# A change to a kernel

A Trainium2 kernel in Tile. Each change is traced through the code before it is run; then its result is given, and at the end why.

## The inputs

From the reference program:

~~~python
D_MODEL = 1024
BATCH = 1
SEQ = 1024
DEPTH = 1
GLA_HEADS = 4
GLA_DK = D_MODEL // 2
GLA_DV = D_MODEL
GLA_HK = GLA_DK // GLA_HEADS
GLA_HV = GLA_DV // GLA_HEADS
GLA_RANK = 16
GLA_TAU = 16.0
GLA_CHUNK = 64
SB_HEADS = 8
SB_WIDTH = D_MODEL
SB_HD = SB_WIDTH // SB_HEADS
SB_BLOCK = 128
N_BRANCH = 2
EPS = 1e-6
SPLIT_SIZES = [GLA_DK, GLA_DK, GLA_DV, GLA_DV, GLA_RANK,
               SB_WIDTH, SB_WIDTH, SB_WIDTH, SB_WIDTH, N_BRANCH * D_MODEL]
SPLIT_IDX = [int(v) for v in np.cumsum(SPLIT_SIZES)[:-1]]
IN_COLS = int(sum(SPLIT_SIZES))
kernel_name = "gla_stickbreaking_gated_hybrid"
_drawn_inputs = setup_inputs
def setup_inputs(seed: int = 0) -> dict:
    key = jax.random.key(seed)
    ks = jax.random.split(key, 12)
    f = jnp.float32
    x = jax.random.normal(ks[0], (BATCH, SEQ, D_MODEL), f)
    norm_g = 1.0 + 0.02 * jax.random.normal(ks[1], (D_MODEL,), f)
    w_in = jax.random.normal(ks[2], (D_MODEL, IN_COLS), f) * D_MODEL ** -0.5
    w_dec_up = jax.random.normal(ks[3], (GLA_RANK, GLA_DK), f) * GLA_RANK ** -0.5
    b_dec = 0.1 * jax.random.normal(ks[4], (GLA_DK,), f)
    gla_norm_g = 1.0 + 0.02 * jax.random.normal(ks[5], (GLA_HV,), f)
    w_pa = jax.random.normal(ks[6], (GLA_DV, D_MODEL), f) * GLA_DV ** -0.5
    w_pb = jax.random.normal(ks[7], (SB_WIDTH, D_MODEL), f) * SB_WIDTH ** -0.5
    b_gate = 0.01 * jax.random.normal(ks[8], (N_BRANCH * D_MODEL,), f)
    w_o = jax.random.normal(ks[9], (D_MODEL, D_MODEL), f) * D_MODEL ** -0.5
    final_g = 1.0 + 0.02 * jax.random.normal(ks[10], (D_MODEL,), f)
    return {"x": x, "norm_g": norm_g, "w_in": w_in, "w_dec_up": w_dec_up, "b_dec": b_dec,
            "gla_norm_g": gla_norm_g, "w_pa": w_pa, "w_pb": w_pb, "b_gate": b_gate,
            "w_o": w_o, "final_g": final_g}
def setup_inputs(seed=0):
    import zlib
    import numpy as np
    out = dict(_drawn_inputs(seed))
    spreads = {}
    factors = {'norm_g': 3.724, 'b_dec': 4.247, 'gla_norm_g': 23.771, 'b_gate': 27.805, 'final_g': 8.518}
    for name, (base, spread) in spreads.items():
        noise = np.random.default_rng([zlib.crc32(name.encode()), seed]).standard_normal(out[name].shape)
        drawn = base * np.exp(spread * noise) if base else spread * noise
        out[name] = __import__('jax').numpy.asarray(drawn.astype(out[name].dtype))
    for name, factor in factors.items():
        out[name] = (out[name] * factor).astype(out[name].dtype)
    return out
~~~

## The kernel

This version passes the check below. Parts that the changes do not touch are left out, as marked.

~~~python
import math
from contextlib import ExitStack
import concourse.bass as bass
import concourse.tile as tile
from concourse import mybir
from concourse._compat import with_exitstack
from concourse.masks import make_identity
F32 = mybir.dt.float32
F32R = mybir.dt.float32r
AF = mybir.ActivationFunctionType
ALU = mybir.AluOpType
PSUM = bass.MemoryType.PSUM
P = 128
T = 1024
D = 1024
KB = D // P
NT = T // P
HALF = 512
EPS = 1e-6
GLA_H = 4
SB_H = 8
DV = 256
CH = 64
NCH = T // CH
TAU = 16.0
RANK = 16
C_GQ, C_GK, C_GV, C_GG, C_GR = 0, 512, 1024, 2048, 3072
C_SQ, C_SK, C_SV, C_SG, C_MA, C_MB = 3088, 4112, 5136, 6160, 7184, 8208
# ... lines 29 to 35 stand in the diff
    def __init__(self, items):
        self.items = list(items)
    def run(self, n=None):
        while self.items and (n is None or n > 0 or not self.items[0][1]):
            f, unit = self.items.pop(0)
            f()
            if unit and n is not None:
                n -= 1
class Pairs:
    def __init__(self, jobs, late):
        self.jobs = [j() for j in jobs]
        self.late = late
        self.at = 0
        self.first = [j["load"] for j in self.jobs[:2]] + self.jobs[0]["split"][:3]
    def run(self, n=None, mid=(), post=()):
        while self.at < 7 * len(self.jobs) and (n is None or n > 0):
            i, u = divmod(self.at, 7)
            nxt = self.jobs[i + 1] if i + 1 < len(self.jobs) else None
            if u == 0:
                self.jobs[i]["split"][3]()
            elif nxt and u in (2, 4, 6):
                nxt["split"][u // 2 - 1]()
            if u == 1 and i + 2 < len(self.jobs):
                self.jobs[i + 2]["load"]()
            for fn, arg in mid:
                fn(arg)
            due = self.late.pop(0) if self.late else None
            self.jobs[i]["unit"](u)
            for fn, arg in post:
                fn(arg)
            if due:
                due()
            self.at += 1
            if n is not None:
                n -= 1
@with_exitstack
def hybrid_layer(ctx: ExitStack, tc: tile.TileContext, x, norm_g, w_in, w_up, b_dec,
                 gla_g, w_pa, w_pb, b_gate, w_o, final_g, out):
    nc = tc.nc
    x2 = x[0]
    o2 = out[0]
    inv_sqrt = 1.0 / math.sqrt(P)
    edge = ctx.enter_context(tc.tile_pool(name="edge", bufs=1, side="right"))
    edge.tile([P, EDGE // 4], F32, tag="edge", name="edge")
    const = ctx.enter_context(tc.tile_pool(name="const", bufs=1))
    dram = ctx.enter_context(tc.tile_pool(name="dram", bufs=1, space=bass.MemoryType.DRAM))
    ps = ctx.enter_context(tc.tile_pool(name="ps", bufs=2, space=PSUM))
    sw = ctx.enter_context(tc.tile_pool(name="sw", bufs=3, reuse_waits="tile"))
    ev = ctx.enter_context(tc.tile_pool(name="ev", bufs=5, reuse_waits="tile"))
# ... lines 85 to 102 left out
    d_s = {nm: dram_set("s" + nm, 2, [P, 2, HALF]) for nm in ("S3", "A22")}
# ... lines 104 to 126 left out
        return sw.tile([P, KB, DV], F32, tag="raw", name="raw", bufs=2)
    def w_tile(s):
        return sw.tile([P, KB, P], F32R, tag="w" + s, name="w" + s)
    def load_w(w, c0, eng=nc.vector, raw=None):
        raw = raw_tile()[:, :, 0:P] if raw is None else raw
# ... lines 132 to 136 left out
        raw = raw_tile()
# ... lines 138 to 170 left out
    def rstd_of(ssq, inv_n, r):
        nc.vector.tensor_scalar(r, ssq, inv_n, EPS, op0=ALU.mult, op1=ALU.add)
        nc.gpsimd.tensor_tensor(r, r, nhalf, op=ALU.pow)
    def pair_job(w, c0, evict, before=None):
# ... lines 175 to 179 left out
            tt = sw.tile([P, 4, 4, P], F32, tag="tt", name="tt", bufs=1)
# ... lines 181 to 196 left out
        splits = [lambda: two(("B11", "B21"), t["b"][:, :, 0]), lambda: two(("T2", "T1"), t["tt"][:, 0:2]),
                  b22, lambda: two(("T3", "T4"), t["tt"][:, 2:4])]
# ... lines 199 to 209 left out
        def unit(u):
            if before:
                before(u)
            if u == 0:
                product("x", "B11", "A11", first=True)
# ... lines 215 to 218 left out
            elif u == 2:
                product("x", "T2", "S2")
                keep("s2", "x")
            elif u == 3:
                product("z", "T1", "S1", first=True)
                keep("s5", "z")
            elif u == 4:
                product("x", "T3", "S3")
                evict(1, 1, t["x"], t["s5"])
            elif u == 5:
                product("z", "B22", "S4")
                evict(1, 0, t["z"], t["s2"])
            else:
                product("x", "T4", "A22")
# ... lines 233 to 240 left out
        return ev.tile([P, 2, HALF], F32R, tag="o", name="o", bufs=3)
# ... lines 242 to 252 left out
    def slot(i, shape, name, dt=F32):
# ... lines 254 to 259 left out
    comb = {"A11": hq[0, 0], "A12": hq[0, 1], "A22": hq[1, 1]}
# ... lines 261 to 263 left out
    vend = const.tile([P, SB_H, NT], F32, tag="vend", name="vend")
# ... lines 265 to 270 left out
    VPRODUCTS = [("A11", "B11"), ("A12", "B21"), ("A22", "T4"), ("S1", "T1"), ("S2", "T2"), ("S4", "B22"), ("S3", "T3")]
# ... lines 272 to 274 left out
            t = sw.tile([P, 4, 4, P], F32, tag="tt", name="vq", bufs=1).rearrange("p a b c -> p (a b c)")
# ... lines 276 to 290 left out
    def vq_sum(nm):
        x1, x2_, where = {"T1": ("B12", "B11", "B11"), "T2": ("B22", "T1", None), "T4": ("B21", "T2", "B21"),
                          "T3": ("B22", "B12", "B12")}[nm]
        dst = vq[where] if where else vq_tile(nm)
        nc.vector.tensor_sub(dst, vq[x1], vq[x2_])
        vq[nm] = dst
# ... lines 297 to 314 left out
    with tc.tile_pool(name="p0", bufs=3, reuse_waits="tile") as p0:
# ... lines 316 to 323 left out
        nc.sync.dma_start(gb, norm_g.partition_broadcast(P))
# ... lines 325 to 341 left out
        def norm_b(tb, g=None):
            out_, in_, gain = ((xss[tb], xts[tb], gb) if g is None else
                               (by_parity(a)[:, g] for a in (xss[tb], xts[tb], gb)))
            nc.vector.scalar_tensor_tensor(out_, in_, rs[tb], gain, op0=ALU.mult, op1=ALU.mult)
# ... lines 346 to 418 left out
    def qk_pair(c0, i, dst):
        def evict(J, n, bank, add):
# ... lines 421 to 423 left out
            nc.sync.dma_start(dst[2 * i + J][:, :, half(n)], o.bitcast(F32))
        return pair_job(w_in, c0 + i * DV, evict)
    def gqk_pair(c0, i, scale, d_e, dst):
        es = {}
        def before(u):
            if u in (0, 3, 4, 5):
                J, n = {0: (0, 0), 3: (1, 1), 4: (1, 0), 5: (0, 1)}[u]
                es[J, n] = ev.tile([P, HALF], F32, tag="f", name="f")
                nc.sync.dma_start(es[J, n], d_e[2 * i + J][:, half(n)])
        def evict(J, n, bank, add):
            h, e = 2 * i + J, es.pop((J, n))
            nc.vector.scalar_tensor_tensor(e, total(bank, add), scale, e, op0=ALU.mult, op1=ALU.mult)
            nc.sync.dma_start(dst[h][:, half(n)], e)
        return pair_job(w_in, c0 + i * DV, evict, before)
    def silu(v, dst):
        o = stage().bitcast(F32)
        nc.scalar.activation(o[:, 0], v, AF.Sigmoid)
        nc.vector.tensor_mul(o[:, 1], v, o[:, 0])
        nc.sync.dma_start(dst, o[:, 1])
    def gg_pair(h):
        return pair_job(w_in, C_GG + h * DV,
                        lambda J, n, bank, add: silu(total(bank, add), d_gg[h][:, J, half(n)]))
    def merge_pair(c0, i, dst):
        def evict(J, n, bank, add):
            if add is None:
                add = ev.tile([P, HALF], F32, tag="f", name="f")
                nc.scalar.activation(add, bank, AF.Copy)
            else:
                total(bank, add)
            nc.sync.dma_start(dst[2 * i + J][:, half(n)], add)
        return pair_job(w_in, c0 + i * DV, evict)
    def sg_pair(i):
        return pair_job(w_in, C_SG + i * DV,
                        lambda J, n, bank, add: silu(total(bank, add), d_sg[2 * i + J][:, half(n)]))
    def sv_pair(i):
        held = []
        def evict(J, n, bank, add):
            if add is None:
                add = ev.tile([P, HALF], F32, tag="f", name="f")
                nc.scalar.activation(add, bank, AF.Copy)
            else:
                total(bank, add)
            h = 2 * i + J
            nc.vector.tensor_copy(vend[:, h, 4 * n:4 * n + 4], add[:, P - 1:HALF:P])
            held.append((J, n, h, add))
            if (J, n) != (1, 1):
                while held:
                    diff(*held.pop())
# ... lines 472 to 481 stand in the diff
                    nc.tensor.transpose(pt[:, b * P:(b + 1) * P], d[:, b * P:(b + 1) * P], ident)
                o = stage()
                split(pt, o[:, 0], o[:, 1])
                for e in range(2):
                    nc.sync.dma_start(d_v[h][:, 4 * n:4 * n + 4, e],
                                      o[:, e].bitcast(F32).rearrange("p (b c) -> p b c", c=P))
            late.append(turn)
        return pair_job(w_in, C_SV + i * DV, evict)
    def gla_qk(i):
        return [gqk_pair(C_GQ, i, inv_sqrt, d_e1, d_gq), gqk_pair(C_GK, i, 1.0, d_e2, d_gk)]
    late = []
    pairs = Pairs([merge_pair(C_MA, i, d_ga) for i in range(3)] +
                  gla_qk(0) + [gg_pair(0), gg_pair(1)] + gla_qk(1) + [gg_pair(2), gg_pair(3)] +
                  [f for i in range(4) for f in (qk_pair(C_SQ, i, d_q), qk_pair(C_SK, i, d_k))] +
                  [sg_pair(i) for i in range(3)] + [merge_pair(C_MB, i, d_gb) for i in range(4)] +
                  [sv_pair(i) for i in range(4)] + [merge_pair(C_MA, 3, d_ga)], late)
    s1 = slot(6, [P, 4 * HALF], "s1").rearrange("p (t c) -> p t c", t=4)
    DEST = {"S1": (2, 4), "S2": (0, 1), "S4": (6, 7), "S3": (3, 5)}
    def h_sum(nm, t):
        a11, a12, a21, a22 = (wh[n, g, t] for n, g in ((0, 0), (0, 1), (1, 0), (1, 1)))
        if nm == "S1":
            nc.vector.tensor_add(a22, a21, a22)
        elif nm == "S2":
            nc.vector.tensor_sub(a22, a22, a11)
        elif nm == "S4":
            nc.vector.tensor_sub(a12, a12, a22)
        else:
            wh["S3", t] = ev.tile([P, HALF], F32, tag="f", name="f").rearrange("p (j c) -> p j c", c=P)
            nc.vector.tensor_sub(wh["S3", t], a11, a21)
    def h_split(nm, t):
        if nm not in comb:
            comb[nm] = tuple((a21b if i < 2 else sp).tile([P, 4, HALF], F32R, tag=SLOTS[i], name=nm, bufs=1)
                             for i in DEST[nm])
        src = {"S1": lambda: wh[1, 1, t], "S2": lambda: wh[1, 1, t], "S3": lambda: wh["S3", t],
               "S4": lambda: wh[0, 1, t]}[nm]()
        split(src, *(a[:, :, t * P:(t + 1) * P] for a in comb[nm]))
    def v_put(n, J, t, c):
        nc.sync.dma_start(d_gv[:, 4 * n + t, DV + J * VH:DV + (J + 1) * VH], c)
    vx = [ps.tile([P, HALF], F32, tag=tag, name="vx")[:, 0:VH] for tag in ("tr", "tr", "z", "z")]
    vy, keep4 = {}, {}
    def v_bank(u, t):
        if u in (0, 4, 6):
            return vx[t]
        if u != 5:
            vy[t] = (ps.tile([P, HALF], F32, tag="av", name="vy", bufs=1) if t == 3 else
                     ps.tile([P, HALF], F32, tag="pp", name="pp", bufs=3))[:, 0:VH]
        return vy[t]
    def v_item(u, jp, t, bank):
# ... lines 530 to 558 left out
    def stack(dst, src, rows):
        for r0, part in zip((0, 32, 64), rows):
            if part == "h":
                nc.scalar.activation(dst[r0:r0 + RANK], src, AF.Copy)
        r0 = 32 * rows.index("l")
        nc.vector.tensor_sub(dst[r0:r0 + RANK], src, dst[0:RANK].bitcast(F32))
# ... lines 565 to 568 left out
    def at(k, fn, *args):
        due[k].append((fn, args))
    for k, nm in ((0, "T1"), (1, "T2"), (6, "T4"), (17, "T3")):
# ... lines 572 to 575 left out
    for nm, ks, ls in (("S1", (3, 3, 4, 8), (10, 10, 15, 16)), ("S2", (19, 19, 20, 21), (23, 23, 24, 26)),
                       ("S4", (27, 27, 28, 29), (30, 30, 31, 32)), ("S3", (34, 34, 35, 36), (38, 38, 39, 40))):
# ... lines 578 to 585 left out
    for k, fn in zip((40, 46, 49, 53, 55), pairs.first):
        at(k, fn)
# ... lines 588 to 590 left out
    for k in range(60):
# ... lines 592 to 599 left out
        for fn, args in due[k]:
            fn(*args)
# ... lines 602 to 625 left out
    def decay_b(h):
        nc.scalar.activation(E[h], E[h], AF.Exp, scale=-1.0)
    def decay_c(h):
        nc.scalar.activation(E[h], E[h], AF.Ln, bias=1.0)
    def decay_d(h):
        nc.vector.scalar_tensor_tensor(E[h], U[h], 0.0, E[h], op0=ALU.min, op1=ALU.subtract)
    def decay_e(h):
        nc.vector.tensor_tensor_scan(U[h], rmask, E[h], 0.0, op0=ALU.mult, op1=ALU.add)
    def decay_f(h):
        nc.scalar.activation(E[h], U[h], AF.Exp, scale=1.0 / TAU)
        nc.scalar.activation(U[h], U[h], AF.Exp, scale=-1.0 / TAU)
# ... lines 637 to 642 left out
    for h, at, mids in ((0, (1, 2, 3, 4, 5, 5, 6, 7, 8), True), (2, (13, 14, 15, 16, 17, 16, 18, 21, 23), False)):
        for i, fn, h_ in ((0, logit, h), (1, logit, h + 1), (1, decay_a, h), (2, decay_b, h), (2, decay_a, h + 1),
                          (3, decay_b, h + 1), (3, decay_c, h), (4, decay_c, h + 1)):
            djobs[at[i]][0].append((fn, h_))
# ... lines 647 to 652 left out
    TSUMS = ((0, 1, 0), (1, 3, 1), (3, 3, 0), (2, 2, 3))
# ... lines 654 to 660 left out
    def tp_sum(j, i):
        dst, x1, x2_ = TSUMS[i]
        nc.vector.tensor_sub(tp[j][:, dst], tp[j][:, x1], tp[j][:, x2_])
# ... lines 664 to 673 left out
    for k, jobs in enumerate(djobs):
        pairs.run(1, *jobs)
        for fn, args in pjobs.get(k, ()):
            fn(*args)
# ... lines 678 to 693 left out
    def t_sum(k, i):
        dst, x1, x2_ = TSUMS[i]
        nc.vector.tensor_sub(wt[k][:, dst], wt[k][:, x1], wt[k][:, x2_])
    def t_store(k, i):
        nc.sync.dma_start((d_tp[:, 3] if k == 8 else d_t[k])[:, 2 * i:2 * i + 2], wt[k][:, 2 * i:2 * i + 2])
    tjobs = [[] for _ in range(GLA_AT - len(djobs))]
    for k in range(9):
        at = max(0, 4 * k - 1)
# ... lines 702 to 706 left out
    for jobs in tjobs:
        pairs.run(1)
        for fn, args in jobs:
            fn(*args)
# ... lines 711 to 723 left out
    def split2(src, shape, tag, bufs=2):
# ... lines 725 to 777 left out
    def mm3(dst, a, b, start=True, stop=True):
        nc.tensor.matmul(dst, a[0], b[0], start=start, stop=False)
        nc.tensor.matmul(dst, a[0], b[1], start=False, stop=False)
        nc.tensor.matmul(dst, a[1], b[0], start=False, stop=stop)
    def gl_out(h, b):
        t, st_ = gblk[h, b], gh[h]
        if b + 1 < NT:
            pu = ps.tile([P, HALF], F32, tag="z", name="pu")
            mm3(pu[:, 0:DV], t["kn"], t["v"])
        po = ps.tile([P, HALF], F32, tag="av", name="po", bufs=1)
        mm3(po[:, 0:DV], t["am"], t["v"], stop=b == 0)
        if b:
            mm3(po[:, 0:DV], t["qs"], st_["Ss"], start=False)
        if b == 0:
            S = st_["S"] = gv.tile([P, DV], F32, tag="S", name="S", bufs=1)
            nc.vector.tensor_copy(S, pu[:, 0:DV])
        elif b + 1 < NT:
            S = st_["S"]
            nc.vector.scalar_tensor_tensor(S, S, st_["fac"][:, 2, b, 0:1], pu[:, 0:DV],
                                           op0=ALU.mult, op1=ALU.add)
        if b + 1 < NT:
            st_["Ss"] = split2(S, [P, DV], "Ss", 1)
        on = t["on"] = gv.tile([P, DV], F32, tag="on", name="on", bufs=1)
        ssq = gv.tile([P, 1], F32, tag="ssq", name="ssq")
        nc.scalar.activation(on, po[:, 0:DV], AF.Square, accum_out=ssq)
        r = gv.tile([P, 1], F32, tag="r", name="r")
        rstd_of(ssq, 1.0 / DV, r)
        nc.vector.tensor_scalar(on, po[:, 0:DV], r, None, op0=ALU.mult)
    def gl_gate(h, b):
        t = gblk[h, b]
        pt = ps.tile([P, HALF], F32, tag="tr", name="tr")
        for j in range(2):
            js = slice(j * P, (j + 1) * P)
            nc.tensor.transpose(pt[:, js], t["on"][:, js], ident)
        for j in range(2):
            js = slice(j * P, (j + 1) * P)
            nc.vector.scalar_tensor_tensor(t["g"][:, j], pt[:, js], vcol[:, 20 + j:21 + j], t["g"][:, j],
                                           op0=ALU.mult, op1=ALU.mult)
        o = stage()[:, :, 0:DV].rearrange("p s (e c) -> p s e c", e=2)
        split(t["g"], o[:, 0], o[:, 1])
        for e in range(2):
            nc.sync.dma_start(d_ogl[e][:, :, h, b * P:(b + 1) * P], o[:, :, e].bitcast(F32))
        if b < 4:
            nc.sync.dma_start(d_g0[h][:, :, b * P:(b + 1) * P], t["g"])
    def gl_sum(h, b):
        if b < 4:
            return
        g, gp = (gblk[h, b][nm] for nm in ("g", "gp"))
# ... lines 826 to 832 stand in the diff
            return
        o = stage().rearrange("p e (s c) -> p e s c", c=P)
        for i, nm in enumerate(("g", "gp")):
            hi, lo = (o[:, e, 2 * i:2 * i + 2] for e in range(2))
            tc.keep_in_program_order(nc.scalar.activation(hi, t[nm], AF.Copy))
            tc.keep_in_program_order(nc.vector.tensor_sub(lo, t[nm], hi.bitcast(F32)))
        for e in range(2):
            nc.sync.dma_start(d_os[:, :, e, h, (b - 4) * P:(b - 3) * P], o[:, e].bitcast(F32))
    gl_half(0, 0)
    gl_load(*steps[0])
    pairs.run(4)
    gl_load(*steps[1])
    gl_local(*steps[0])
    pairs.run(2)
    for s, (h, b) in enumerate(steps):
        if s + 2 < len(steps):
            gl_load(*steps[s + 2])
        if b % 4 == 1 and s + 4 < len(steps):
            h2, b2 = steps[s + 4]
            gl_half(h2, b2 // 4)
        if s + 1 < len(steps):
            gl_local(*steps[s + 1])
        pairs.run(2)
        if s > 1:
            gl_sums_out(*steps[s - 2])
        gl_g(h, b)
        pairs.run(2)
        if s:
            gl_gate(*steps[s - 1])
        gl_out(h, b)
        if s:
            gl_sum(*steps[s - 1])
    pairs.run(3)
    gl_sums_out(*steps[-2])
    gl_gate(*steps[-1])
    gl_sum(*steps[-1])
    pairs.run(2)
    gl_sums_out(*steps[-1])
    gl_ctx.close()
    sl_ctx, sr_ctx = ExitStack(), ExitStack()
    sl = sl_ctx.enter_context(tc.tile_pool(name="sl", bufs=2, reuse_waits="tile"))
    qts, kts, vts = {}, {}, {}
    def load_head(h):
        kts[h] = sl.tile([P, 2, T], F32R, tag="k", name="k")
        nc.sync.dma_start(kts[h].bitcast(F32), d_k[h])
        vts[h] = [sl.tile([P, NT // 2, 2, P], F32R, tag="v", name="v", bufs=3) for _ in range(2)]
        for i, v in enumerate(vts[h]):
            nc.sync.dma_start(v.bitcast(F32), d_v[h][:, 4 * i:4 * i + 4])
# ... lines 881 to 906 left out
    near = [(sw.tile([P, 4 * HALF], F32R, tag="tt", name="ath", bufs=1),
             sw.tile([P, 4 * HALF], F32R, tag="raw", name="atl", bufs=2)),
            tuple(sb.tile([P, 13 * P], F32R, tag="at" + s, name="at" + s, bufs=1) for s in "hl")]
# ... lines 910 to 914 left out
    def scores(h, i):
# ... lines 916 to 918 left out
        om = bets[h, i] = sb.tile([P, T], F32, tag="be", name="be", bufs=4)
        npc = 1 if L <= HALF else 2
        w = L // npc
        for pc in reversed(range(npc)):
# ... lines 923 to 928 left out
            nc.scalar.activation(om[:, off + pc * w:off + (pc + 1) * w], zt[:, 0:w], AF.Sigmoid, scale=-inv_sqrt)
        rest = om[:, off:T][:, ::-1]
        nc.vector.tensor_tensor_scan(rest, rest, m1[:, off:T][:, ::-1], 1.0, op0=ALU.mult, op1=ALU.max)
    def turn(h, i):
        be = bets.pop((h, i))
        g, q = divmod(i, 4)
        L = (i + 1) * P
        def go(tag, keys, dst):
# ... lines 937 to 940 left out
            split(pt[:, 0:len(keys) * P].rearrange("p (a b) -> p a b", a=len(keys)), *dst)
# ... lines 942 to 944 left out
    def values(h, g):
# ... lines 946 to 960 left out
        for q in range(4):
            cs = slice(q * P, (q + 1) * P)
            nc.vector.scalar_tensor_tensor(gate[:, cs], pav[:, cs], vend[:, h, 4 * g + q:4 * g + q + 1], gate[:, cs],
                                           op0=ALU.add, op1=ALU.mult)
# ... lines 965 to 967 left out
        raw = raws[key] = raw_tile().rearrange("p a b -> p (a b)")[:, 0:2 * len(ns) * HALF].rearrange(
            "p (e t) -> p e t", e=2)
# ... lines 970 to 972 left out
        raw = raws.pop(key)
# ... lines 974 to 986 left out
    def unit(key, quads, n, fn):
        return (lambda: fn(proj_t(ws[key], quads, n)), True)
# ... lines 989 to 993 left out
    AO = {"A11": ("a11", 0, 0), "A12": ("a21", 1, 0), "A22": ("a21", 1, 1), "S1": ("a11", 1), "S2": ("a12", 2),
          "S3": ("a22", 0), "S4": ("a12", 3)}
# ... lines 996 to 1003 left out
    def wq_dma(nm, ii, raw):
        raw = raw.rearrange("p k c -> p (k c)").rearrange("p (j c) -> p j c", j=4)
        if nm[0] == "T":
            nc.sync.dma_start(raw, d_tp[:, :, ("T1", "T3", "T4", "T2").index(nm), ii * DV:(ii + 1) * DV])
# ... lines 1008 to 1018 left out
    def wload(nm, ii):
        def go():
            raw = wk.pop(0)
            wq_split(nm, ii, wq_dma(nm, ii, raw))
            wk.append(raw)
        return (go, False)
# ... lines 1025 to 1037 left out
        return ev.tile([P, HALF], F32, tag="f", name="f")
# ... lines 1039 to 1043 left out
            if J:
                nc.sync.dma_start(o[:, 1], d_u[i][:])
    def out_put(J, n, i, pt, add, gate_, res):
        eb = 2 * i + J
        tc.keep_in_program_order(nc.scalar.activation(gate_, gate_, AF.Sigmoid, bias=vcol[:, eb:eb + 1]))
        nc.vector.tensor_add(res, pt, add)
        nc.vector.tensor_mul(res, res, gate_)
        nc.sync.dma_start(d_ma[eb][:, half(n)], res)
    def pa_a(i):
        pt = pa_mm("A11", "B11", i)
        ps1[i] = f_tile()
        nc.scalar.activation(ps1[i], pt, AF.Copy)
        pt, u = pa_mm("S2", "T2", i), f_tile()
        nc.vector.tensor_add(u, pt, ps1[i])
        nc.sync.dma_start(d_u[i][:], u)
    def pa_b(i):
        out_load()
        o = og[0, 0, i]
        out_put(0, 0, i, pa_mm("A12", "B21", i), ps1.pop(i), o[:, 0], o[:, 1])
    def pa_c(i):
        out_load()
        o = og[1, 0, i]
        pt, w = pa_mm("S1", "T1", i), f_tile()
        nc.vector.tensor_add(w, pt, o[:, 1])
        nc.sync.dma_start(d_w[i][:], w)
        out_put(1, 0, i, pa_mm("S4", "B22", i), w, o[:, 0], o[:, 1])
    pd = {}
    def pd_load(i, Js=(1, 0)):
        def go():
            d = pd.setdefault(i, {})
            for J in Js:
                if J:
                    d["o"] = stage().bitcast(F32)
                nm, src = (("u", d_u), ("w", d_w))[J]
                d[nm] = (f_tile() if i != 2 else
                         sw.tile([P, 4, P], F32, tag="d" + "hl"[J], name="pd", bufs=1).rearrange("p a c -> p (a c)"))
                nc.sync.dma_start(d["o"][:, J], d_ga[2 * i + J][:, half(1)])
                nc.sync.dma_start(d[nm], src[i][:])
        return (go, False)
    def pa_d(i, J):
        d = pd[i]
        d["pt"] = pa_mm("S3", "T3", i) if J else pa_mm("A22", "T4", i, d["pt"])
        out_put(J, 1, i, d["pt"], d["wu"[1 - J]], d["o"][:, J], d["wu"[1 - J]])
    def unit_of(fn, *args):
        return (lambda: fn(*args), True)
    A, B, C = ([unit_of(fn, i) for i in range(4)] for fn in (pa_a, pa_b, pa_c))
    line = [gate_load(6), gate_load(7), gate(6, 0), gate(7, 0), o_dma("A11"), o_dma("S2"), gate(6, 1), wload("B11", 0),
            gate(7, 1), (out_load, False), wload("T2", 0), wload("B21", 0), o_dma("A12"),
# ... lines 1092 to 1099 stand in the diff
    st.run(2)
    scores(*steps[0])
    scores(*steps[1])
    for s, (h, i) in enumerate(steps):
        if i % 2 == 0 and s + 6 < len(steps):
            h2, i2 = steps[s + 6]
            load_q(h2, i2 // 2)
        if i == 3 and h + 1 < SB_H:
            load_head(h + 1)
        if s + 2 < len(steps):
            scores(*steps[s + 2])
        st.run(PA_PLAN.get((h, i), 0))
        turn(h, i)
        if i == 2 and h:
            values(h - 1, 1)
        elif i == 5:
            values(h, 0)
    values(SB_H - 1, 1)
    wk.clear()
    sl_ctx.close()
    sr_ctx.close()
    pq = ctx.enter_context(tc.tile_pool(name="pq", bufs=1, side="right", reuse_waits="tile"))
    px = ctx.enter_context(tc.tile_pool(name="px", bufs=1, side="right", reuse_waits="tile"))
    fg = pq.tile([P, D], F32, tag="fg", name="fg", bufs=1)
    ssq = pq.tile([P, NT, 2], F32, tag="ssq", name="ssq", bufs=1)
    mo_ctx = ExitStack()
    mo = mo_ctx.enter_context(tc.tile_pool(name="mo", bufs=1, reuse_waits="tile"))
    def place(i, nm):
        pool, tag = ((px, "x0"), (px, "x1"), (hp, "a11"), (hp, "a12"), (hp, "a22"), (a21b, "a21"))[i]
        return quarter(pool, nm, tag)
    def in_w():
        return [tuple(sw.tile([P, KB, P], F32R, tag=tag, name=tag).rearrange("p k c -> p (k c)")
                      .rearrange("p (j c) -> p j c", j=2) for tag in ("wh", "wl")) for _ in range(2)]
    oraw, op = {}, {}
    PLACES = {"bA11": 0, "bB11": 1, "bA12": 2, "bB21": 3, "bS2": 4, "bT2": 5, "bS1": 1, "bT1": 2, "bS3": 3,
              "bS4": 4, "bB22": 5, "bA22": 2, "bT4": 3,
              "A11": 0, "A12": 1, "B11": 4, "B21": 5, "T2": 2, "S2": 3, "T1": 4, "S1": 0, "B22": 5, "S4": 1, "T3": 2,
              "S3": 3, "A22": 0}
    WQ = {"B11": (0, 0), "B21": (1, 0), "B22": (1, 1)}
    def mo_tile(nm, j):
        return mo.tile([P, HALF], F32, tag=f"{nm}{j}", name=nm)
    def a_load(nm, js):
        n, e = int(nm[1]) - 1, int(nm[2]) - 1
        for j in js:
            oraw["b" + nm, j] = mo_tile(nm, j)
            last = nc.sync.dma_start(oraw["b" + nm, j], d_osb[2 * j + e][:, half(n)])
        return last.ins
# ... lines 1147 to 1153 stand in the diff
                eng.tensor_tensor(dst, oraw[pre + x1, j], oraw[pre + x2_, j], op=fn)
                oraw[pre + nm, j] = dst
    def o_load(nm, tag="raw"):
        raw = (raw_tile().rearrange("p k c -> p (k c)") if tag == "raw" else
               sw.tile([P, 4, 4, P], F32, tag="tt", name="tt", bufs=1).rearrange("p q a c -> p (q a c)"))
        oraw[nm] = raw = raw.rearrange("p (j c) -> p j c", j=4)
        b, core = nm[0] == "b", nm.lstrip("b")
        if core[0] == "T":
            for j in range(4):
                nc.sync.dma_start(raw[:, j], d_t[j + (0 if b else 4)][:, ("T1", "T3", "T4", "T2").index(core)])
        elif core in WQ:
            e, J = WQ[core]
            for j in range(4):
                rows = slice((2 * j + e) * P, (2 * j + e + 1) * P)
                if b:
                    nc.sync.dma_start(raw[:, j].rearrange("p (i c) -> p i c", c=P),
                                      w_pb[rows].rearrange("p (i e c) -> p e i c", e=2, c=P)[:, J])
                else:
                    nc.sync.dma_start(raw[:, j], w_o[rows, half(J)])
        else:
            for i in range(2):
                nc.sync.dma_start(raw[:, 2 * i:2 * i + 2], d_s[nm][i][:])
    def o_ends(nm, js):
        if nm not in op:
            op[nm] = (in_w() if nm == "bT3" else quarter(po[0], "wT4", "ad") if nm == "T4" else
                      place(PLACES[nm], nm))
        if isinstance(js, int):
            src = oraw[nm, js] if (nm, js) in oraw else oraw[nm][:, js]
            return (*(a[:, js] for a in op[nm]), src)
        i = js[0]
        hi, lo = op[nm][i] if isinstance(op[nm], list) else (a[:, 2 * i:2 * i + 2] for a in op[nm])
        return hi, lo, oraw[nm][:, 2 * i:2 * i + 2]
    def o_hi(nm, js):
        hi, _, src = o_ends(nm, js)
        nc.scalar.activation(hi, src, AF.Copy)
    def o_lo(nm, js):
        hi, lo, src = o_ends(nm, js)
        nc.vector.tensor_sub(lo, src, hi.bitcast(F32))
    def o_split(nm, jss):
        for js in jss:
            o_hi(nm, js)
# ... lines 1195 to 1213 stand in the diff
    o_split("bB11", AB[:1])
    pa_d(1, 0)
# ... lines 1216 to 1237 stand in the diff
    PRODUCTS = [("A11", "B11"), ("A12", "B21"), ("S2", "T2"), ("S1", "T1"), ("S3", "T3"), ("S4", "B22"), ("A22", "T4")]
    xa = [ps.tile([P, HALF], F32, tag=tag, name="xa") for tag in ("tr", "tr", "z", "z")]
    za, gates, kept = {}, {}, {}
    def a_product(u, i):
        a, b_ = (op["b" + nm] for nm in PRODUCTS[u])
        first = u in (0, 1, 3)
        if u in (1, 3):
            za[i] = (ps.tile([P, HALF], F32, tag="av", name="za", bufs=1) if u == 3 and i == 3 else
                     ps.tile([P, HALF], F32, tag="pp", name="pp", bufs=3))
        bank = za[i] if u in (1, 3, 5) else xa[i]
        for j in range(4):
            (ah, al), (bh, bl) = part_of(a, j, slice(0, HALF)), part_of(b_, j, slice(i * P, (i + 1) * P))
            nc.tensor.matmul(bank, bh, ah, start=first and j == 0, stop=False, skip_group_check=True)
            nc.tensor.matmul(bank, bh, al, start=False, stop=False, skip_group_check=True)
            nc.tensor.matmul(bank, bl, ah, start=False, stop=j == 3, skip_group_check=True)
    OUT = {1: (0, 0, "A11", "A11"), 4: (1, 1, "A22", "N"), 5: (1, 0, "A12", "A12"), 6: (0, 1, "A21", "A21")}
    def gate_load(u, i):
        if u in OUT:
            J, n = OUT[u][:2]
            o = gates[u, i] = stage().bitcast(F32)
            nc.sync.dma_start(o[:, 0], d_gb[2 * i + J][:, half(n)])
            nc.sync.dma_start(o[:, 1], d_ma[2 * i + J][:, half(n)])
    def gate_sig(u, i):
        if u in OUT:
            eb = 2 * i + OUT[u][0]
            nc.scalar.activation(gates[u, i][:, 0], gates[u, i][:, 0], AF.Sigmoid, bias=vcol[:, 8 + eb:9 + eb])
    def a_keep(u, i):
        if u in (0, 2):
            if u == 0 and i == 0:
                kept["k"] = [sw.tile([P, 2, HALF], F32, tag=tag, name="kept") for tag in ("wh", "wl")]
            kept[i] = kept["k"][i // 2][:, i % 2]
            nc.scalar.activation(kept[i], xa[i], AF.Copy)
        elif u == 3:
            kept["z", i] = ev.tile([P, HALF], F32, tag="f", name="f")
            nc.scalar.activation(kept["z", i], za[i], AF.Copy)
    def a_merge(u, i):
        if u not in OUT:
            return
        _, _, nm, where = OUT[u]
        o = gates.pop((u, i))
        bank = xa[i] if u in (4, 6) else za[i]
        if u != 6:
            t = kept["z", i] if u == 4 else kept[i]
            nc.vector.tensor_add(t, bank, t)
            bank = t
        nc.vector.tensor_mul(o[:, 0], bank, o[:, 0])
        m = oraw[nm, i] = mo_tile(where, i)
        nc.vector.tensor_add(m, o[:, 0], o[:, 1])
        if u == 4:
            nc.sync.dma_start(d_s["A22"][i // 2][:, i % 2], m)
    ys, last_y = {}, []
    py = []
    def y_load(n, t):
        if n == 0 or t < 2:
            y = sw.tile([P, D], F32, tag=("wh", "wl")[t % 2], name="y")
            ys[n, t] = [y[:, half(J)] for J in range(2)]
        elif t == 2:
            ys[n, t] = [sw.tile([P, 4, P], F32, tag="d" + e, name="yd", bufs=1).rearrange("p a c -> p (a c)")
                        for e in "hl"]
        else:
            y = py[0].tile([P, D], F32, tag="y", name="y")
            last_y.append(y)
            ys[n, t] = [y[:, half(J)] for J in range(2)]
        r0 = n * HALF + t * P
        for J in range(2):
            nc.sync.dma_start(ys[n, t][J], x2[r0:r0 + P, half(J)])
    parts = {0: [("bS2", 0), ("bS2", 1)], 1: [("bS2", 2), ("bS2", 3)], 2: [("bT2", (0,))], 3: [("bT2", (1,))],
             8: [("bS1", 0), ("bS1", 1), ("A11", 0)], 9: [("bS1", 2), ("bS1", 3), ("A11", 1)],
             10: [("bT1", (0,)), ("A11", 2)], 11: [("bT1", (1,)), ("A11", 3)],
             12: [("bS3", 0), ("bS3", 1), ("bT3", (0,))], 13: [("bS3", 2), ("bS3", 3), ("bT3", (1,))],
             14: [("bS4", 0), ("bS4", 1), ("bB22", (0,))], 15: [("bS4", 2), ("bS4", 3), ("bB22", (1,))],
             **{16 + j: [("bA22", j)] for j in range(4)}, **{20 + j: [("bT4", j)] for j in range(4)},
             24: [("B11", (0,))], 25: [("B11", (1,))], 26: [("B21", (0,))], 27: [("B21", (1,))],
             28: [("A12", 0), ("A12", 1)], 29: [("A12", 2), ("A12", 3)], 30: [("T2", (0,))], 31: [("T2", (1,))],
             32: [("S2", 0), ("S2", 1)], 33: [("S2", 2), ("S2", 3)], 34: [("T1", (0,))], 35: [("T1", (1,))],
             36: [("S1", 0), ("S1", 1)], 37: [("S1", 2), ("S1", 3)], 38: [("B22", (0,))], 39: [("B22", (1,))],
             40: [("S4", 0), ("S4", 1)], 41: [("S4", 2), ("S4", 3)], 42: [("T3", (0,))], 43: [("T3", (1,))],
             44: [("S3", (0,))], 45: [("S3", (1,)), ("T4", (0,))], 46: [("T4", (1,))], 47: [("A22", (0,))],
             48: [("A22", (1,))]}
    loads = {6: ("bB22", "tt"), 10: ("bT4",), 14: ("B11",), 16: ("B21", "tt"), 24: ("T2",), 26: ("T1",),
             28: ("B22", "tt"), 32: ("T3",), 38: ("T4",), 41: ("S3", "tt"), 43: ("A22",)}
    merged = {**{28 + j: (j, ("S1", "S2")) for j in range(4)}, **{33 + j: (j, ("S4",)) for j in range(4)},
              **{37 + j: (j, ("S3",)) for j in range(4)}}
    def his(k):
        for nm, js in parts.get(k, []):
            o_hi(nm, js)
# ... lines 1324 to 1329 stand in the diff
            if nms == ("S3",):
                nc.sync.dma_start(d_s["S3"][j // 2][:, j % 2], oraw.pop(("S3", j)))
        if k in loads:
            o_load(*loads[k])
    items = [(u, i) for u in range(7) for i in range(4)]
    his(0)
    for k, it in enumerate(items):
        if k + 3 < len(items):
            gate_load(*items[k + 3])
        a_product(*it)
        a_keep(*it)
        if k == 23:
            los(k)
        a_merge(*it)
        if k != 23:
            los(k)
        if k + 1 < len(items):
            gate_sig(*items[k + 1])
        his(k + 1)
        if k >= 24:
            y_load(0, k - 24)
    xb = [ps.tile([P, HALF], F32, tag=tag, name="xb") for tag in ("tr", "tr", "z", "z")]
    zb, pre = {}, {}
    def product(bank, a, b, t, first, cols=slice(0, HALF)):
        bank = bank[:, cols]
        for j in range(4):
            (ah, al), (bh, bl) = part_of(op[a], j, slice(t * P, (t + 1) * P)), part_of(op[b], j, cols)
            nc.tensor.matmul(bank, ah, bh, start=first and j == 0, stop=False, skip_group_check=True)
            nc.tensor.matmul(bank, ah, bl, start=False, stop=False, skip_group_check=True)
            nc.tensor.matmul(bank, al, bh, start=False, stop=j == 3, skip_group_check=True)
    def fresh_bank():
        return ps.tile([P, HALF], F32, tag="pp", name="pp", bufs=3)
    def add(n, t, J, bank):
        nc.vector.tensor_add(ys[n, t][J], bank, ys[n, t][J])
    def square(n, t, J):
        i = n * 4 + t
        junk = ps.tile([P, HALF], F32, tag="av", name="junk", bufs=1)
        nc.scalar.activation(junk, ys[n, t][J], AF.Square, accum_out=ssq[:, i, J:J + 1])
    def factor(n, t, J):
        i = n * 4 + t
        if (n, t) not in pre:
            pre[n, t] = pq.tile([P, 2], F32, tag="pre", name="pre", bufs=8)
            nc.vector.tensor_scalar(pre[n, t][:, 0:1], ssq[:, i, J:J + 1], D * EPS, None, op0=ALU.add)
        else:
            r = pre[n, t][:, 1:2]
            nc.vector.tensor_scalar(r, ssq[:, i, J:J + 1], pre[n, t][:, 0:1], 1.0 / D, op0=ALU.add, op1=ALU.mult)
            nc.gpsimd.tensor_tensor(r, r, nhalf, op=ALU.pow)
    def put(n, t, eng, J):
        r0 = n * HALF + t * P
        eng.dma_start(o2[r0:r0 + P, half(J)], ys[n, t][J])
    def scale(n, t, J):
        y = ys[n, t][J]
        nc.vector.scalar_tensor_tensor(y, y, pre[n, t][:, 1:2], fg[:, half(J)], op0=ALU.mult, op1=ALU.mult)
# ... lines 1383 to 1385 left out
        add(n, t, J, zb.pop(t) if u in (1, 4) else zb[t] if u == 3 else xb[t])
# ... lines 1387 to 1391 left out
    def evict_c(u, t):
        if u == 4:
            for J in range(2):
                scale(0, t, J)
                put(0, t, nc.sync, J)
        elif u == 5:
            nc.vector.tensor_mul(ys[1, t][1], ys[1, t][1], fg[:, half(1)])
        elif u == 6:
            scale(1, t, 0)
            put(1, t, nc.sync, 0)
            nc.scalar.activation(ys[1, t][1], ys[1, t][1], AF.Copy, scale=pre[1, t][:, 1:2])
            put(1, t, nc.scalar, 1)
    def item(u, t):
# ... lines 1405 to 1407 left out
        product(bank, *(("A11", "B11"), ("A12", "B21"), ("S2", "T2"), ("S1", "T1"), ("S4", "B22"), ("S3", "T3"),
                        ("A22", "T4"))[u], t, u in (0, 1, 3))
# ... lines 1410 to 1431 left out
            py.append(ctx.enter_context(tc.tile_pool(name="py", bufs=1, reuse_waits="tile")))
# ... lines 1433 to 1437 left out
    r = pre[1, 3][:, 1:2]
    for i in range(2):
        cs = slice(i * 2 * P, (i + 1) * 2 * P)
        bank = (xb[3], fresh_bank())[i]
        product(bank, "A22", "T4", 3, i == 1, cs)
# ... lines 1443 to 1445 left out
        if i == 0:
            for e in late:
                evict_c(*e)
            nc.vector.tensor_add(sq[:, 2:3], sq[:, 0:1], pre[1, 3][:, 0:1])
            nc.vector.tensor_mul(y[:, cs], y[:, cs], fg[:, cs])
        else:
            nc.vector.tensor_scalar(r, sq[:, 1:2], sq[:, 2:3], 1.0 / D, op0=ALU.add, op1=ALU.mult)
            nc.gpsimd.tensor_tensor(r, r, nhalf, op=ALU.pow)
            nc.vector.tensor_mul(y[:, cs], y[:, cs], fg[:, cs])
    cut = 5 * P
    nc.vector.tensor_scalar(y[:, 0:cut], y[:, 0:cut], r, None, op0=ALU.mult)
    nc.scalar.activation(y[:, cut:D], y[:, cut:D], AF.Copy, scale=r)
# ... lines 1458 to 1461 left out
_INS = ["x", "norm_g", "w_in", "w_dec_up", "b_dec", "gla_norm_g", "w_pa", "w_pb", "b_gate",
        "w_o", "final_g"]
# ... lines 1464 to 1479 left out
~~~

## The check

Each version is built for the chip and then run in the instruction-level simulator with its race detector on. The run must end, and the outputs must be finite and agree with the reference within bounds. A version can fail by a data race, a semaphore race, a deadlock, NaN or inf, wrong values, a read of memory that it has not written, or a refusal by the build. The simulator fills memory that was never written with NaN and refuses most reads of bytes that still belong to an earlier tile. Tile gives a tile its slot at its first write; tiles of one tag take their slots in the order in which the code first writes them, while other ready work may be reordered; a deadlock over slots is found when the kernel is built.

## Change 1, to the kernel above

~~~diff
--- before.py
+++ after.py
@@ -29,7 +29,7 @@
 PA_PLAN = {**{(h, 6): 2 if h == 5 else 1 for h in range(8)}, **{(h, 3): 1 for h in (0, 1, 2, 4, 6)}}
 BANKS = {"pp": 3, "z": 2}
 WARM = (13, 4)
-GLA_AT = 67
+GLA_AT = 69
 EDGE = 224
 SCRATCH = 1024
 class Line:
@@ -472,10 +472,7 @@
         def diff(J, n, h, add):
             d = ev.tile([P, HALF], F32, tag="f", name="f")
             nc.vector.tensor_sub(d[:, 1:HALF], add[:, 0:HALF - 1], add[:, 1:HALF])
-            if n:
-                nc.vector.tensor_sub(d[:, 0:1], vend[:, h, 3:4], add[:, 0:1])
-            else:
-                nc.vector.tensor_scalar(d[:, 0:1], add[:, 0:1], -1.0, None, op0=ALU.mult)
+            nc.scalar.activation(d[:, 0:1], add[:, 0:1], AF.Identity, scale=-1.0, bias=vend[:, h, 3:4] if n else 0.0)
             def turn():
                 pt = ps.tile([P, HALF], F32, tag="tr", name="tr")
                 for b in range(4):
@@ -826,7 +823,7 @@
         for dst, x1, x2_, fn in ((g[:, 1], g[:, 0], g[:, 1], ALU.add), (g[:, 0], gp[:, 0], g[:, 0], ALU.subtract),
                                  (gp[:, 0], g[:, 1], gp[:, 0], ALU.subtract),
                                  (gp[:, 1], gp[:, 1], gp[:, 0], ALU.subtract)):
-            nc.gpsimd.tensor_tensor(dst, x1, x2_, op=fn)
+            tc.keep_in_program_order(nc.gpsimd.tensor_tensor(dst, x1, x2_, op=fn))
     def gl_sums_out(h, b):
         t = gblk.pop((h, b))
         if b < 4:
@@ -1092,8 +1089,7 @@
             A[0], B[0], A[1], wload("B11", 1), wload("T2", 1), B[1], wload("B21", 1), o_dma("S3"),
             A[2], B[2], A[3], wload("T1", 0), wload("B22", 0), o_dma("S1"), o_dma("S4"), B[3], wload("T1", 1),
             C[0], o_dma("A22"), C[1], wload("B22", 1), wload("T3", 0), C[2], C[3], wload("T4", 0),
-            wload("T3", 1), pd_load(0), pd_load(1),
-            pd_load(2)]
+            wload("T3", 1), pd_load(0), pd_load(1)]
     st = Line(line)
     wk += [wraw.rearrange("p k c -> p (k c)")[:, i * KB * P:(i + 1) * KB * P].rearrange("p (k c) -> p k c", c=P)
            for i in range(2)]
@@ -1147,7 +1143,7 @@
     def sums(pre, js, nms, eng):
         for j in js:
             for nm in nms:
-                x1, x2_, fn, where = {"S1": ("A21", "A22", ALU.add, None), "S3": ("A11", "A21", ALU.subtract, "A21"),
+                x1, x2_, fn, where = {"S1": ("A21", "A22", ALU.add, None), "S3": (*(("A22", "S2") if pre else ("A11", "A21")), ALU.subtract, "A21"),
                                       "S2": ("S1", "A11", ALU.subtract, "A11" if pre else "A22"),
                                       "S4": ("A12", "S2", ALU.subtract, "A12")}[nm]
                 dst = oraw[pre + where, j] if where else mo_tile("A22" if pre == "" else "N", j)
@@ -1195,19 +1191,22 @@
             o_lo(nm, js)
     po = []
     ALL, AB = range(4), ((0,), (1,))
-    a_load("A11", ALL)
+    with tc.issue_after(a_load("A11", ALL)):
+        pd_load(2)[0]()
     o_load("bB11")
     wlast = wq_dma("T4", 1, mo.tile([P, KB, P], F32, tag="wr", name="wlast"))
     a_load("A12", ALL)
     a_load("A21", range(3))
-    last_a = a_load("A22", range(3))
+    a_load("A22", range(3))
+    a_load("A21", [3])
+    last_a = a_load("A22", [3])
     manual = ExitStack()
     manual.enter_context(tc.manual_schedule(engines={mybir.EngineType.Activation, mybir.EngineType.DVE,
                                                      mybir.EngineType.PE}))
+    pa_d(0, 1)
     o_split("bA11", (0, 1))
-    pa_d(0, 1)
+    pa_d(1, 1)
     o_split("bA11", (2, 3))
-    pa_d(1, 1)
     wq_split("T4", 1, wlast)
     pa_d(0, 0)
     pd_load(3, (1,))[0]()
@@ -1216,22 +1215,19 @@
     pd_load(3, (0,))[0]()
     with tc.issue_after(last_a):
         o_load("bB21")
-        a_load("A21", [3])
-        a_load("A22", [3])
         o_load("bT2", "tt")
-    sums("b", range(3), ("S1", "S3", "S2"), nc.gpsimd)
+        nc.sync.dma_start(fg, final_g.partition_broadcast(P))
+    o_split("bB11", AB[1:])
     pa_d(2, 1)
-    o_split("bB11", AB[1:])
-    nc.sync.dma_start(fg, final_g.partition_broadcast(P))
+    o_split("bA12", (0, 1))
     pa_d(3, 1)
-    o_split("bA12", (0, 1))
+    o_split("bA12", (2, 3))
+    o_load("bT1")
     pa_d(2, 0)
-    o_split("bA12", (2, 3))
-    sums("b", [3], ("S1", "S3", "S2"), nc.gpsimd)
-    o_load("bT1")
+    sums("b", [0], ("S1", "S2"), nc.vector)
     pa_d(3, 0)
     o_split("bB21", AB)
-    sums("b", ALL, ("S4",), nc.gpsimd)
+    sums("b", range(1, 4), ("S1", "S2"), nc.vector)
     o_load("bT3")
     def part_of(w, j, cols):
         return (v[:, j % 2, cols] for v in w[j // 2]) if isinstance(w, list) else (v[:, j, cols] for v in w)
@@ -1324,6 +1320,8 @@
     def los(k):
         for nm, js in parts.get(k, []):
             o_lo(nm, js)
+        if 3 <= k < 7:
+            sums("b", [k - 3], ("S3", "S4"), nc.vector)
         if k in merged:
             j, nms = merged[k]
             sums("", [j], nms, nc.vector)
~~~

### Trace

**Step 1. The hunks in order.**
- H1: `GLA_AT` 67 → 69; the length of `tjobs` and the number of `pairs.run(1)` calls before the GLA phase.
- H2: in `diff`, column 0 of `d` (tag "f") is written by one ScalarE `Identity` with bias `vend[:, h, 3:4]` or 0.0.
- H3: `gl_sum` GpSimd ops get `keep_in_program_order`.
- H4: `pd_load(2)` leaves `line`; tags "o", "dh", "dl".
- H5: for `pre == "b"`, S3 becomes A22 − S2, written into the A21 tiles.
- H6: `pd_load(2)` is traced under `issue_after` the last A11 load; `A21[3]` and `A22[3]` load earlier; `pa_d` and `o_split` swap.
- H7: the `fg` load moves; the b-sums move from GpSimd to VectorE, S1 and S2 only; `pa_d`, `o_split`, `o_load("bT1")` are reordered.
- H8: `los(k)` forms bS3 and bS4 for j = k − 3 at k = 3..6.

**Step 2. H1.** The pairs list has 3+2+2+2+2+8+3+4+4+1 = 31 jobs, 217 units. Two more units run before GLA and everything later shifts two units earlier. GLA needs jobs 3..10, units 21..76. Head 3 gates come from job 10 (units 70..76), still to run in the GLA phase and now issued earlier relative to their readers. `tjobs` indices reach about 4·8 − 1 = 31 plus offsets, and the list only grows. Does a unit now read something not yet written? The inputs `d_e1`/`d_e2` come from `djobs`, which precede `tjobs`. `self.at < 7 * len(self.jobs)` stops extra runs. The `late` list drains one item per unit, and the final job `merge_pair(C_MA, 3, d_ga)` has 7 units after the last `sv_pair`, as before. Producers only move earlier.

**Step 3. H2.** The op computes `Identity(-1·add + bias)`: vend − add for n = 1, −add for n = 0, the same values as the removed lines. `add` is an SBUF "f" tile and `vend` an SBUF [P,1] fp32 slice. The Trainium skill, "ScalarE: Activation LUTs", says the affine takes an immediate or a per-partition pointer and that identity is filler in every table set. Is `vend[:, h, 3]` written first? Evict order is (0,0), (1,1), (1,0), (0,1). (1,1) is held; at (1,0) the copy writes `vend[:, h, 0:4]` before `while held: diff(...)`. For J = 0, n = 0 comes first. VectorE writes `d[:, 1:HALF]`, ScalarE `d[:, 0:1]`, and the transposes read after both through tile dependencies.

**Step 4. H3.** The four ops keep their traced order, which their in-place data chain already demands. Only an ordering hint is added.

**Step 5. H5, the algebra.** S1 = A21 + A22 and S2 = S1 − A11. So A22 − S2 = A11 − A21, the old S3, up to fp32 rounding. The new form is needed because S2 is written over the A11 tile (`"A11" if pre`).

**Step 6. H7/H8, tile contents per j.**
- S1 goes to `mo_tile("N", j)`, reading A21 and A22; all four j are loaded before the first `sums`.
- S2 overwrites A11[j]. Both `o_split("bA11", ...)` calls are traced before it.
- S3 reads `oraw["bA22", j]` and `oraw["bS2", j]`, writing A21[j]. Its other reader, S1, is done; there is no product on bA21.
- S4 = A12 − S2 over A12[j]; both `o_split("bA12", ...)` calls come earlier.

**Step 7. Are S2 and A22 intact when `los(3..6)` reads them?** `a_merge` reallocates `mo_tile(where, i)` with bufs=1. Items: u = 1 is k = 4..7, with where "A11", i = k − 4.
- k = 3: u = 0, no merge; `los(3)` does j = 0, reading the A11-tag tile 0 (S2[0]).
- k = 4: merge takes tag A110, after its readers at k = 3; `los(4)` does j = 1.
- k = 5: merge takes A111; `los(5)` does j = 2.
- k = 6: merge takes A112; `los(6)` does j = 3.
- k = 7: merge takes A113.

Each S2[j] is read at k = j + 3, one step before its slot is reused at k = j + 4, and on the same VectorE queue, so no slot cycle forms. The splits of bS2 sit at k = 0, 1. bA22 is split at k = 16..19; tag A22j is reallocated by `sums("", S1)` at k = 28+. Tag Nj is reused at k = 16..19, after the bS1 splits at 8, 9.

**Step 8. Consumers.** bS3 is split at `his(12)`/`his(13)`, bS4 at 14, 15; the last writer is `los(6)`. Tag A12j is reused at u = 5 (k = 20..23) and A21j at u = 6 (k = 24..27), both after those splits. `his(0)` reads bS2[0], [1], written by the two `sums` calls before `items`. The keys `oraw["bA11", j]` and `oraw["A11", i]` differ. All operands are SBUF fp32 [128, 512] from partition 0, legal for VectorE.

**Step 9. H4/H6, `pd_load(2)`.** It was the last item of `line`; it is now traced later, after the pools close. It takes one "o" slot (bufs=3) and "dh"/"dl" (bufs=1) from `sw` and `ev`, which stay open. With pd 0, 1, 2 the three "o" slots are full, as before. Did `pd_load(1)` still run inside the head loop? `st.run(2)` plus `PA_PLAN` gives 2 + 9 + 5 = 16 units; `line` holds 4 gates + A, B, C 12 = 16. After the last unit the loop continues through non-unit items (`not self.items[0][1]`), so the tail drains. The sources `d_u[2]`, `d_w[2]`, `d_ga[4..5]` are written earlier by `pa_a`, `pa_c` and `merge_pair`. The first reader is `pa_d(2, 1)`. `pd_load(3, (1,))` follows `pa_d(0, 0)`, which frees an "o" slot.

**Step 10. Operand places under the manual schedule.** bA11 → px x0, bB11 → px x1, bA12 → a11, bB21 → a12. `pa_d` reads AO S3 ("a22") and A22 ("a21"). So bS2 (a22) and bT2 (a21) are split from `his(0)` on, after all `pa_d`. `o_split("bA12")` into a11 replaces S1, whose readers `pa_c` are finished. `wq_split("T4", 1, wlast)` precedes `pa_d(2, 0)`; the body of `pa_mm` is left out.

**Step 11. The "raw" tag, bufs=2.** Order: bB11, bB21, bT1, bT3. bT1 needs bB11's slot, freed by `o_split("bB11", AB[1:])`, traced earlier. bT3 needs bB21's slot, freed by `o_split("bB21", AB)` just above. The next load, bT4 at k = 10, is unchanged. Could the Sync queue block at bT1 before a store that VectorE needs? bT1 waits only on splits traced before it, and the reordering moves no such split after it.

**Step 12. `fg` and early loads.** `fg` lives in `pq`, written once and read at the end. `A21[3]`/`A22[3]` write `mo` tiles earlier; the pool is opened after `sl_ctx.close()`, and Tile makes those writes wait on the old tiles' release. No tags are added, so space is unchanged.

**Step 13. Weighing.** No fault follows from the printed lines. The riskiest new access is `los(k)` reading bS2[j] in the A11-tag tile, closed by `3 <= k < 7` placing j = k − 3 one item before `a_merge` reuses that tag at k = j + 4. A slot deadlock from the reordering under the manual schedule is the remaining risk. The forecast is a pass.

Verdict before the run: it passes the check (chance of passing: 80 in 100).

### Result

The version passed the check.

## Why change 1 passed

A near version deadlocked:

~~~text
DeadlockException: Deadlock detected!
Tile A11_10641 (needed by I-10642, InstTensorTensor from kernel.py::1281) is waiting for a slot of tag 'A110' of pool 'mo' (bufs=1); all of that tag's slots are held by A11_10283.
Tile o_10623 (needed by I-10624, InstDMACopy from kernel.py::1254) is waiting for a slot of tag 'o' (without tag= or offset=, a tile's tag is its name) of pool 'ev' (bufs=3); all of that tag's slots are held by o_10566, o_10587, o_10605.
Tile raw_10770 (needed by I-10771, InstDMACopy from kernel.py::1159) is waiting for a slot of tag 'raw' (without tag= or offset=, a tile's tag is its name) of pool 'sw' (bufs=2); all of that tag's slots are held by raw_10479, raw_10534.
[cut]
~~~

From that version to this one:

~~~diff
--- before.py
+++ after.py
@@ -1321,6 +1321,6 @@
         for nm, js in parts.get(k, []):
             o_lo(nm, js)
-        if 4 <= k < 12:
-            sums("b", [k % 4], ("S3" if k < 8 else "S4",), nc.vector)
+        if 3 <= k < 7:
+            sums("b", [k - 3], ("S3", "S4"), nc.vector)
         if k in merged:
             j, nms = merged[k]
~~~

The weakest place is the bufs=1 tag 'A110' of pool `mo`. S2 is written over the loaded A11 tile (`"A11" if pre`), and both bS3 (A22 − S2) and bS4 (A12 − S2) read it. At k = 4 + i, `a_merge` takes that tag again with `mo_tile(where, i)`, traced before `los(k)`.

The rule comes from the code and the message: a new tile gets the slot only after the old tile's last reader, and `manual_schedule` holds DVE to its traced order. The Trainium skill, "PSUM — Partial Sum Buffer", states that the VectorE queue is strict FIFO.

`if 3 <= k < 7:` with `[k - 3]` reads S2[j] at k = j + 3, one item before the reuse at j + 4.

The near version read S2[0] in `los(4)` and `los(8)`, behind the merge of k = 4. I-10642 at line 1281, which is `tensor_add(m, o[:, 0], o[:, 1])` in `a_merge`, waits for 'A110'. The holder A11_10283 is the only earlier tile of that tag, the one from `a_load("A11", ALL)` that now holds S2[0], and its readers stand behind the add on VectorE. The 'o' and 'raw' waits likely follow: that add would free a gate tile, and the splits that free 'raw' come later. That build gives no program.

Before the change these sums were traced ahead of `items`. The chip was not run.

The trace in hindsight. Step 7 decided it: S2[j] is read at k = j + 3 and its tag is retaken at k = j + 4, the margin that the near version lost. The result settles step 13's doubt about a slot deadlock under the manual schedule. Resting on left-out lines or a guess: step 2 (the `tjobs` offsets, and where the last pair units run), step 3 (the place of the (0,0) and (0,1) evicts), step 9 (that `gate` items count as units), step 10 (`pa_mm`, the weight places) and step 12 (how Tile orders reuse after a pool closes).

To carry over. When work that reads an in-place tile is moved later into a loop on an engine held to traced order, find the trip and the position within it where that tile's bufs=1 tag is allocated again. If that first write is on that engine too, every reader on it must be traced before that first write.
